# Two-layer transformer with modulation, pooling branch, biased attention, convolution and gated outputs

A Trainium2 kernel in raw Bass, and a series of changes to it. Each change is traced through the code, then its result is given.

PE works through 141 weight slabs; the first twelve run unsplit from `raw`, and later ones are split by ACT into `whi` and by DVE into `wlo`, then multiplied as three products, most of them into the two `Z` banks in turn. `hi_done`, `lo_done`, `pe_half` and `z_free` carry each slab from engine to engine. Beside the slabs, DVE adds modulation units into the two halves of `acc`, Pool clears a half for each piece, PE sums its columns into `O`, and DVE keeps the sums in `mod`, ordered by `ada_done`, `acc_zero`, `mod_sum` and `mod_done`. Attention goes head by head: Pool scales the distance mask, DVE adds it to the scores, ACT takes the exponential, and PE multiplies by the values into `O`. The query square sums are column sums of `T` and `SG`, which PE places in `M` and counts on `qk_stat`.

## The inputs

The reference program's inputs, by name, type and shape:

~~~text
x: float32 [1, 256, 2048]
c: float32 [1, 2048]
norm_g: float32 [2, 2048]
ada_w: float32 [2, 2048, 6144]
ada_b: float32 [2, 6144]
w_out: float32 [2, 2048, 2048]
ev_w_in: float32 [1, 2048, 6144]
pool_w: float32 [1, 4, 256, 256]
pool_scale: float32 [1, 1024]
moba_qn: float32 [1, 128]
moba_kn: float32 [1, 128]
od_w_in: float32 [1, 2048, 7752]
dsa_qn: float32 [1, 128]
dsa_kn: float32 [1, 128]
conv_w: float32 [1, 31, 1024]
conv_b: float32 [1, 1024]
conv_ln_g: float32 [1, 1024]
conv_ln_b: float32 [1, 1024]
~~~

## The kernel

This version passes the check below. Parts that the changes do not touch are left out, as marked.

~~~python
from contextlib import ExitStack
import concourse.bass as bass
from concourse import mybir
F32 = mybir.dt.float32
F32R = mybir.dt.float32r
ALU = mybir.AluOpType
ACT = mybir.ActivationFunctionType
AX_X = mybir.AxisListType.X
P = 128
D_MODEL = 2048
SEQ = 256
HALF = D_MODEL // 2
KC = D_MODEL // P
HC = HALF // P
QT = SEQ // P
EPS = 1e-6
BIG = 2.56e32
NEG_INF = -1e30
DSA_SEL = SEQ // 4
IDX_HEADS = 8
IDX_DIM = 64
CONV_WIDTH = 31
PAD = CONV_WIDTH - 1
KEYS = P + SEQ
U0, Q0, V0, G0, O0 = 0, 8, 24, 32, 48
AB1, QI1, KW1, Q1, V1, G1, O1 = 64, 80, 84, 85, 101, 109, 125
N_SLABS = 141
AHEAD = 2
K0, K1 = Q0 + 8, Q1 + 8
PIECE = 1024
UNITS = D_MODEL // P
GROUP = 4
FIRST = 4 * UNITS
PIECES = [("h", 0, 0), ("h", 0, 1), ("h", 0, 2), ("h", 0, 3), ("h", 1, 0), ("h", 1, 1), ("gate", 0, 0),
          ("gate", 0, 1), ("h", 1, 2), ("h", 1, 3), ("gate", 1, 0), ("gate", 1, 1)]
UNIT_RATES = ((10, 34, 2), (34, 45, 1), (45, 47, 2), (47, 48, 1), (48, 62, 2),
              (62, 70, 1), (70, 72, 2), (110, 111, 2), (112, 113, 2), (115, 117, 1), (121, 125, 1), (125, 132, 2))
H_PIECE = {0: (0, 1, 2, 3), 1: (4, 5, 8, 9)}
GATE = {0: 6, 1: 10}
WIDE = (12, 8)
UNSPLIT = WIDE[0]
C_C = 0
C_NORM = C_C + KC
C_ADAB = C_NORM + 2 * KC
C_PSC = C_ADAB + len(PIECES) * HC
C_QK = C_PSC + HC
C_CW = C_QK + 4
C_CB = C_CW + HC * CONV_WIDTH
C_LG = C_CB + HC
C_LB = C_LG + HC
N_PAR = C_LB + HC
# ... lines 52 to 71 left out
def build(nc, xT, params, pool_w, w_slabs, ada_units, x1_dram, outT):
    ctx = ExitStack()
    with ctx:
        def sb(name, shape, dt=F32):
            return ctx.enter_context(nc.sbuf_tensor(name, shape, dt))
        def sem(name):
            return ctx.enter_context(nc.semaphore(name))
# ... lines 79 to 87 left out
        X = sb("X", [P, KC, SEQ])
        V = sb("V", [P, QT, HALF])
        Y = sb("Y", [P, HC, SEQ])
        U = sb("U", [P, HC, PAD + SEQ])
        T = sb("T", [P, 2, SEQ])
        SG = sb("SG", [P, 2, SEQ])
        SP = sb("SP", [P, 2, KEYS])
        PTs = sb("PTs", [P, 2, KEYS])
        KD = sb("KD", [P, QT, P])
        D = sb("D", [P, KEYS])
        MK = sb("MK", [P, KEYS])
        DS = sb("DS", [P, 2, KEYS])
        ident = sb("ident", [P, P])
        ones = sb("ones", [P, P])
        QI = sb("QI", [P, IDX_HEADS // 2, SEQ])
        KW = sb("KW", [P, SEQ])
        KI = sb("KI", [P, SEQ])
# ... lines 105 to 115 left out
        m8 = sb("m8", [P, QT, 8])
        wi = sb("wi", [P, QT, IDX_HEADS])
        lnh = sb("lnh", [P, 2 * HC])
        qgain = sb("qgain", [P, 2])
        ksum = sb("ksum", [P, QT, HC])
        rc = sb("rc", [P, 16])
        psum = [ctx.enter_context(nc.psum_tensor(f"bank{i}", [P, 512], F32)) for i in range(8)]
        Z, S, PT, O, M, XB = psum[0:2], psum[2:4], psum[4], psum[5], psum[6], psum[7]
        squares = SP[:, 0, 0:SEQ]
        VX = V[:].rearrange("p a (b t) -> p (a b) t", t=SEQ)
        KT = X[:, HC:2 * HC, :].rearrange("p a t -> p (a t)").rearrange("p (q n) -> p q n", q=QT)
        PW = V[:].rearrange("p a (b c) -> p (a b) c", c=512).rearrange("p g (k n) -> p g k n", k=2)
        poolA, poolB = (t[:].rearrange("p a b -> p (a b)")[:, 0:2 * (SEQ + 16)].rearrange("p (c t) -> p c t", c=2)
# ... lines 129 to 136 left out
        z_free = [sem(f"z_free{i}") for i in range(2)]
        ada_done = sem("ada_done")
        acc_zero = sem("acc_zero")
        mod_sum = sem("mod_sum")
        half_sum = sem("half_sum")
        mod_done = sem("mod_done")
        cexp = sem("cexp")
        const = sem("const")
        pool_self = sem("pool_self")
        dve_seq = sem("dve_seq")
        act_seq = sem("act_seq")
        sq_done = sem("sq_done")
        stat_done = sem("stat_done")
# ... lines 150 to 155 left out
        q_read = sem("q_read")
        s_read = sem("s_read")
        xr_done = sem("xr_done")
        h_done = sem("h_done")
        hhi_done = sem("hhi_done")
        hlo_done = sem("hlo_done")
        qk_stat = sem("qk_stat")
        tanh_done = sem("tanh_done")
        gated = sem("gated")
        ghi_done, glo_done = sem("ghi_done"), sem("glo_done")
        gain_ready = sem("gain_ready")
        xr_in = [sem(f"xr_in{i}") for i in range(4)]
        store = [sem(f"store{i}") for i in range(4)]
# ... lines 169 to 181 left out
        N_TAPS = HC * CONV_WIDTH
        block = ctx.enter_context(nc.Block())
        def run(eng, w0, w1, step):
            with eng.Fori(0, (w1 - w0) // 2) as t:
                step(w0, t)
                step(w0 + 1, t)
            if (w1 - w0) % 2:
                step(w1 - 1, None)
        def now(w, t):
            return w if t is None else w + 2 * t
        def unit_slot(n):
# ... lines 193 to 212 left out
        def wide(s):
            return (Z[0], Z[1], S[0], S[1], PT, XB)[s // 2][:, s % 2 * SEQ:(s % 2 + 1) * SEQ]
        def flat(ap):
            return ap.rearrange("p a t -> p (a t)")
        def bank_uses(w, t):
            return w // 2 if t is None else w // 2 + t
        def spare_half(half):
            return Y[:, 4 * half:4 * half + 4, :].rearrange("p a (b n) -> p (a b) n", n=P)
        def load_spare(eng):
            eng.wait_ge(ada_done, FIRST + 4)
            for half in range(2):
                eng.dma_start(spare_half(half), w_slabs[UNSPLIT:UNSPLIT + 1, :, 8 * half:8 * half + 8, :]
# ... lines 225 to 248 left out
        def _(sp):
# ... lines 250 to 252 left out
            def load_units(n, count, t):
                for u in range(count):
                    unit = n + u if t is None else n + u + 4 * t
                    if n >= FIRST:
                        sp.wait_ge(ada_done, unit + 1)
                    elif unit >= 8:
                        sp.wait_ge(ada_done, unit - 3)
                    sp.dma_start(unit_at(n + u), ada_units[bass.ds(unit, 1)].rearrange("a p n -> p (a n)"))\
                      .then_inc(ada_in[unit_slot(n + u)], 16)
            load_units(0, 6, None)
            sp.dma_start(X[:], xT).then_inc(x_in, 16)
            def load_halves(p):
                for n in range(UNITS):
                    unit, half, u = UNITS * p + n, n // 8, n % 8
                    sp.wait_ge(ada_done, unit - 3)
                    sp.dma_start(unit_at(unit).rearrange("p (a n) -> p a n", a=2),
                                 ada_units[UNITS * p + 2 * u:UNITS * p + 2 * u + 2, :,
# ... lines 270 to 281 left out
            load_units(*units_at(12), None)
            def step(w, t):
                load_slab(sp, w + AHEAD, t)
                load_units(*units_at(w), t)
# ... lines 286 to 299 left out
        def _(pool):
            n = [0]
            def own(ins):
                n[0] += 1
                ins.then_inc(pool_self, 1)
                pool.wait_ge(pool_self, n[0])
            pool.memset(acc[:, 0, :], 0.0).then_inc(acc_zero, 1)
            pool.memset(acc[:, 1, :], 0.0).then_inc(acc_zero, 1)
            pool.memset(tab[:], 1.0).then_inc(const, 1)
            pool.memset(ones[:], 1.0).then_inc(const, 1)
            own(pool.memset(ident[:], 0.0))
            pool.affine_select(out=ident[:], in_=ident[:], compare_op=ALU.not_equal, fill=1.0, base=0,
                               pattern=[[-1, P]], channel_multiplier=1).then_inc(const, 1)
            pool.memset(U[:, :, 0:PAD], 0.0).then_inc(const, 1)
            pool.iota(rc[:], pattern=[[1, 16]], base=1, channel_multiplier=0,
                      allow_small_or_imprecise_dtypes=True).then_inc(const, 1)
            for c0, c1, q0 in ((0, P, 0), (P, KEYS, P)):
                own(pool.iota(D[:, c0:c1], pattern=[[1, c1 - c0]], base=-q0, channel_multiplier=-1,
                              allow_small_or_imprecise_dtypes=True))
                own(pool.affine_select(out=D[:, c0:c1], in_=D[:, c0:c1], compare_op=ALU.is_ge, fill=-BIG,
                                       base=q0, pattern=[[-1, c1 - c0]], channel_multiplier=1))
            def clear(piece):
                pool.wait_ge(mod_sum, piece - 1)
                pool.memset(acc[:, piece % 2, :], 0.0).then_inc(acc_zero, 1)
            def slopes(layer, heads=range(HC)):
                mask = D if layer == 0 else MK
                for h in heads:
                    a = HC * layer + h
                    if a >= 2:
                        pool.wait_ge(s_added, a - 1)
                    pool.tensor_scalar(DS[:, a % 2, :], mask[:], 2.0 ** -(h + 1), None, ALU.mult)\
                        .then_inc(ds_ready, 1)
            def load_x(layer, m):
                src = xT if layer == 0 else x1_dram
                if m >= 2:
                    pool.wait_ge(pv_done, HC * (layer + 1))
                    out = VX[:, 4 * (m - 2):4 * (m - 1), :]
                elif layer == 0:
                    pool.wait_ge(d_ready, 4)
                    out = U[:, 4 * m:4 * (m + 1), PAD:PAD + SEQ]
                else:
                    pool.wait_ge(ln_out, HC)
                    out = U[:, 4 * m:4 * (m + 1), PAD:PAD + SEQ]
                pool.dma_start(out, src[:, 4 * m:4 * m + 4, :]).then_inc(xr_in[m], 16)
            def add_square(j):
                pool.wait_ge(sq_done, KC + j + 1)
                if j == 0:
                    own(pool.tensor_copy(squares, T[:, 0, :]))
                else:
                    own(pool.tensor_tensor(squares, squares, T[:, j % 2, :], ALU.add))
                pool.sem_inc(stat_done, 1)
# ... lines 351 to 353 left out
                               X[:, 4 * m:4 * m + 4, :]).then_inc(store[m], 16)
            clear(2)
            clear(3)
            clear(4)
            clear(5)
            pool.dma_start(PW, pool_w).then_inc(pw_in, 16)
            clear(6)
            load_x(0, 0)
            load_x(0, 1)
            slopes(0, range(0, 2))
            clear(7)
            slopes(0, range(2, HC))
            load_x(0, 2)
            load_x(0, 3)
            own(pool.memset(PTs[:, 0, :], 0.0))
            for c0, c1, q0 in ((0, P, 0), (P, KEYS, P)):
                pool.affine_select(out=PTs[:, 0, c0:c1], in_=PTs[:, 0, c0:c1], compare_op=ALU.is_ge,
                                   fill=NEG_INF, base=q0, pattern=[[-1, c1 - c0]],
                                   channel_multiplier=1).then_inc(cm_ready, 1)
            clear(8)
            pool.wait_ge(pt_done, HC)
            add_square(0)
            add_square(1)
            clear(9)
            for m in range(3):
                for j in range(4 * m + 2, 4 * m + 6):
                    add_square(j)
                store_x(0, m)
            clear(10)
            store_x(0, 3)
            clear(11)
            pool.wait_ge(z_free[KW1 % 2], KW1 // 2 + 2)
            pool.dma_start(KI[IDX_DIM:2 * IDX_DIM, :], KW[0:IDX_DIM, :]).then_inc(ki_in, 16)
            pool.wait_ge(mask_ready, 1)
            slopes(1)
            for m in range(4):
                pool.wait_ge(store[m], 16)
            load_x(1, 2)
            load_x(1, 3)
            load_x(1, 0)
            load_x(1, 1)
            for m in range(3):
                store_x(1, m)
            for m in range(3):
                pool.wait_ge(store[m], 32)
        @block.scalar
        def _(act):
            act.sem_inc(pe_half, 4)
            act.sem_inc(hi_done, 2 * UNSPLIT)
            n = [0]
            def own(ins):
                n[0] += 1
                ins.then_inc(act_seq, 1)
                act.wait_ge(act_seq, n[0])
            def hi(w, t, halves=(0, 1)):
                for half in halves:
# ... lines 410 to 415 left out
                    if w >= UNSPLIT + 2:
                        act.wait_ge(pe_half, 2 * now(w, t) + half + 1)
                    act.activation(whi[:, slot], raw[:, slot], ACT.Copy).then_inc(hi_done, 1)
            def product(w, t):
                act.wait_ge(pe_half, 2 * now(w, t) + 2 + 4)
            def root(i, cols):
                act.wait_ge(var_ready, i + 1)
# ... lines 423 to 427 left out
            def full_h(chunks):
                for j in chunks:
# ... lines 430 to 433 left out
                    act.wait_ge(h_done, j + 1)
                    act.activation(hhi[:, j, :], X[:, j, :], ACT.Copy).then_inc(hhi_done, 1)
            def upper_h(layer, chunks):
                for j in chunks:
                    col = shift_col(layer, j)
                    act.wait_ge(xr_done, KC * layer + j + 1)
                    act.activation(hhi[:, j, :], X[:, j, :], ACT.Identity, bias=mod[:, col:col + 1])\
                        .then_inc(hhi_done, 1)
            def step_qk(w, t, q0, kind, layer):
                hi(w + AHEAD, t)
                evict_qk(w, t, q0, kind, layer)
            def evict_qk(w, t, q0, kind, layer):
                product(w, t)
                gain = qgain[:, layer:layer + 1] if kind == "q" else 1.0
                act.activation(X[:, bass.ds(now(w, t) - q0, 1), :].rearrange("p a t -> p (a t)"),
                               Z[w % 2][:, 0:SEQ], ACT.Copy, scale=gain)
                act.activation(T[:, w % 2, :], Z[w % 2][:, 0:SEQ], ACT.Square).then_inc(z_free[w % 2], 1)
            def evict_k(w, k0):
                pair = (w - k0) // 2
                if (w - k0) % 2:
                    product(w, None)
                    bank = Z[(k0 + pair) % 2]
                    act.activation(KT[:, :, 2 * P * pair:2 * P * (pair + 1)],
                                   bank[:].rearrange("p (a b) -> p a b", a=QT), ACT.Copy)
                    if pair:
                        b = (k0 + pair - 1) % 2
                        act.wait_ge(z_free[b], (k0 + 1 - b) // 2 + 1 + 2 * ((pair - 1) // 2 + 1))
                    for n in range(4):
                        q, h = n // 2, 2 * pair + n % 2
                        ins = act.activation(SG[:, q, n % 2 * P:(n % 2 + 1) * P], bank[:, n * P:(n + 1) * P],
                                             ACT.Square, accum_out=ksum[:, q, h:h + 1])
                    ins.then_inc(z_free[(k0 + pair) % 2], 2)
            def evict_v(w, v0, layer):
                pair = (w - v0) // 2
# ... lines 468 to 487 left out
            def attend(layer, i):
                if 0 <= i + 2 < HC:
                    a = HC * layer + i + 2
                    if i + 2 == 0:
                        act.wait_ge(rr_ready, layer + 1)
                    if a:
                        act.wait_ge(kb_done, a)
                    for q in range(QT):
                        col = KC * q + HC + i + 2
                        e = act.activation(KD[:, q, :], KT[:, q, (i + 2) * P:(i + 3) * P], ACT.Copy,
                                           scale=rr[:, col:col + 1])
                    e.then_inc(kdiag, 1)
                if 0 <= i - 1 < HC:
                    a = HC * layer + i - 1
                    act.wait_ge(pt_done, a + 1)
                    if a >= 2:
                        act.wait_ge(pv_done, a - 1)
                    act.activation(PTs[:, a % 2, :], PT[:, 0:KEYS], ACT.Copy).then_inc(pt_copied, 1)
                if 0 <= i - 2 < HC:
                    a = HC * layer + i - 2
                    act.wait_ge(pv_done, a + 1)
                    act.activation(X[:, i - 2, :], O[:, 0:SEQ], ACT.Copy).then_inc(o_copied, 1)
                if 0 <= i < HC:
                    a = HC * layer + i
                    act.wait_ge(max_done, a + 1)
                    for q, (c0, c1) in enumerate(((0, P), (P, KEYS))):
                        e = act.activation(SP[:, a % 2, c0:c1], SP[:, a % 2, c0:c1], ACT.Exp,
                                           bias=nm[:, a % 2, q:q + 1], accum_out=ls[:, a % 2, q:q + 1])
                        e.then_inc(exp_done, 1)
# ... lines 517 to 548 left out
            hi(12, None)
            act.wait_ge(pe_half, 2 * WIDE[0] + 4)
            act.wait_ge(hlo_done, KC)
            for s in range(8):
# ... lines 553 to 557 left out
                if s == 1:
                    hi(13, None)
            for i in range(4):
                act.activation(X[:, i, :], wide(8 + i), ACT.Copy, scale=qgain[:, 0:1])
                act.activation((T, SG)[i // 2][:, i % 2, :], wide(8 + i), ACT.Square).then_inc(q_read, 1)
            hi(14, None)
            act.wait_ge(qk_stat, 4)
            evict_qk(12, None, Q0, "q", 0)
            step_qk(13, None, Q0, "q", 0)
            step_qk(14, None, Q0, "q", 0)
            pool_evict(0)
            step_qk(15, None, Q0, "q", 0)
            for w in range(K0, V0):
# ... lines 571 to 588 left out
            def square_new(j, t):
                w = O0 + j
                act.wait_ge(z_free[w % 2], bank_uses(w, t) + 2)
                act.wait_ge(stat_done, KC + now(j, t) - 1)
                act.activation(T[:, j % 2, :], flat(X[:, bass.ds(now(j, t), 1), :]), ACT.Square)\
                   .then_inc(sq_done, 1)
# ... lines 595 to 629 left out
            for w in (71, 72):
                hi(w, None)
            act.wait_ge(pe_half, 2 * (AB1 + WIDE[1]) + 4)
            for pair in range(4):
                half_a, tanh_b = (T, SG)[pair % 2][:, 0, :], (T, SG)[pair % 2][:, 1, :]
# ... lines 635 to 705 left out
        def _(pe):
# ... lines 707 to 709 left out
            def keep_warm(count, bank=PT):
                for _ in range(count):
                    mm(bank[:, 0:P], ones[:], ident[:], start=True, stop=True)
            def slab(w, t, ahi, alo, gated_last=None, between=None):
                out = Z[w % 2][:, 0:SEQ]
                pe.wait_ge(z_free[w % 2], bank_uses(w, t) + 1)
                for half in range(2):
                    s = half_slot(w, half)
                    pe.wait_ge(lo_done, 2 * now(w, t) + half + 1 + 4)
                    for k in range(8):
                        c = 8 * half + k
                        if gated_last is not None and c >= KC - 2:
                            pe.wait_ge(glo_done, gated_last - KC + c + 1)
                        mm(out, whi[:, s, k, :], ahi[:, c, :], start=(c == 0), stop=False)
                        mm(out, whi[:, s, k, :], alo[:, c, :], start=False, stop=False)
                        last = mm(out, wlo[:, s, k, :], ahi[:, c, :], start=False, stop=(c == KC - 1))
                        if between is not None and c < KC - 1:
                            between(c)
                    last.then_inc(pe_half, 1)
            def slab_both(w, t, gated_last=None, between=None):
                out = Z[w % 2]
                pe.wait_ge(z_free[w % 2], bank_uses(w, t) + 1)
                for half in range(2):
                    s = half_slot(w, half)
                    pe.wait_ge(lo_done, 2 * now(w, t) + half + 1 + 4)
                    for k in range(8):
                        c = 8 * half + k
# ... lines 737 to 767 left out
            def unsplit_chunk(c):
                pe.wait_ge(h_done, c + 1)
                for s in range(WIDE[0]):
                    half, k = (WIDE[0] * c + s) // 8, (WIDE[0] * c + s) % 8
                    slot = half_slot(0, half)
                    if s == 0 or k == 0:
                        pe.wait_ge(raw_in[slot], 16 * half_uses(0, half, None))
                    last = mm(wide(s), raw[:, slot, k, :], X[:, c, :], start=(c == 0 and s % 2 == 0), stop=(c == KC - 1),
                              skip_group_check=True)
                    if k == 7:
                        last.then_inc(pe_half, 1)
            def slab_h(w, t):
                slab(w, t, hhi, hlo)
            def slab_g(w, t):
                slab(w, t, ghi, glo)
            def by_token(bank, chunk, first, last):
# ... lines 784 to 794 left out
                ins.then_inc(spread, 1)
            def reduce_part(p, j, half=False):
                if j == 0 and not half:
                    pe.wait_ge(ada_done, UNITS * (p + 1) + 4)
                    if p >= 1:
                        pe.wait_ge(mod_done, p)
                    if p >= 6:
                        pe.wait_ge(o_copied, HC if p < 10 else 2 * HC)
                ins = mm(O[:, j:j + 1], acc[:, p % 2, j * P:(j + 1) * P], ones[:, 0:1], start=True, stop=True)
                if j == HC - 1:
                    ins.then_inc(mod_sum, 1)
                return ins
            def reduce_piece(p):
                for j in range(HC):
                    reduce_part(p, j)
            def with_piece(p):
                return lambda c: c < HC and reduce_part(p, c)
            def qk_stats(w, t, q0):
                pe.wait_ge(z_free[w % 2], bank_uses(w, t) + 2)
                for q in range(QT):
                    ins = mm(M[:, bass.ds(q * KC + now(w, t) - q0, 1)], T[:, w % 2, q * P:(q + 1) * P],
                             ones[:, 0:1], start=True, stop=True)
                ins.then_inc(qk_stat, 1)
            def pool_product(g):
                if g == 0:
                    pe.wait_ge(pw_in, 16)
                pe.wait_ge(d_ready, g + 1)
                if g:
                    pe.wait_ge(pool_out, 2 * g)
                for o in range(2):
                    for k in range(2):
                        ins = mm(PT[:, o * SEQ:(o + 1) * SEQ], PW[:, g, k, o * P:(o + 1) * P],
                                 Y[:, 2 * g + k, :], start=(k == 0), stop=(k == 1))
                ins.then_inc(pool_mm, 1)
            def slab_v(w, v0, keys=False):
                pair, second = (w - v0) // 2, (w - v0) % 2
                b = (v0 + pair) % 2
                bank = Z[b]
                if not second:
                    pe.wait_ge(z_free[b], (v0 + 1 - b) // 2 + 1 + 2 * (pair // 2))
                for half in range(2):
                    s = half_slot(w, half)
                    pe.wait_ge(lo_done, 2 * w + half + 1 + 4)
                    for k in range(4):
                        c = 8 * second + 4 * half + k
                        upper, lower = flat(whi[:, s, 2 * k:2 * k + 2, :]), flat(wlo[:, s, 2 * k:2 * k + 2, :])
                        if keys:
                            upper, lower = (x[:, s].rearrange("p (a k) n -> p a k n", a=2)[:, :, k, :]
                                            for x in (whi, wlo))
                        for q in range(QT):
                            out, tokens = bank[:, q * SEQ:(q + 1) * SEQ], slice(q * P, (q + 1) * P)
                            if keys:
                                out = out.rearrange("p (a n) -> p a n", a=2)
                            mm(out, hhi[:, c, tokens], upper, start=(c == 0 and q == 0), stop=False,
                               skip_group_check=True)
                            mm(out, hlo[:, c, tokens], upper, start=False, stop=False, skip_group_check=True)
                            last = mm(out, hhi[:, c, tokens], lower, start=False, stop=(c == KC - 1),
                                      skip_group_check=True)
                    last.then_inc(pe_half, 1)
            def attend(layer, v0, w):
# ... lines 855 to 884 left out
                    ins.then_inc(pt_done, 1)
                if 0 <= i - 2 < HC:
                    a, h = HC * layer + i - 2, i - 2
                    pe.wait_ge(pt_copied, a + 1)
                    b = (v0 + h // 2) % 2
                    pe.wait_ge(z_free[b], (v0 + 1 - b) // 2 + 1 + 2 * (h // 4 + 1))
                    pe.wait_ge(mod_done, 6 if layer == 0 else 10)
                    if a:
                        pe.wait_ge(o_copied, a)
                    mm(O[:, 0:SEQ], V[:, 0, h * P:(h + 1) * P], PTs[:, a % 2, 0:SEQ], start=True, stop=False)
                    mm(O[:, P:SEQ], V[:, 1, h * P:(h + 1) * P], PTs[:, a % 2, SEQ:KEYS],
                       start=False, stop=True).then_inc(pv_done, 1)
            def logits(hh):
                c, p0 = hh // 2, IDX_DIM * (hh % 2)
                keys = KW if p0 == 0 else KI
                if hh == 0:
                    pe.wait_ge(z_free[KW1 % 2], KW1 // 2 + 2)
                    pe.wait_ge(s_read, 8)
                if hh == 1:
                    pe.wait_ge(ki_in, 16)
                if hh >= 2:
                    pe.wait_ge(relu, hh - 1)
                mm(S[hh % 2][:, 0:P], QI[p0:p0 + IDX_DIM, c, 0:P], keys[p0:p0 + IDX_DIM, 0:P],
                   start=True, stop=True)
                mm(S[hh % 2][:, P:KEYS], QI[p0:p0 + IDX_DIM, c, P:SEQ], keys[p0:p0 + IDX_DIM, :],
                   start=True, stop=True).then_inc(logit, 1)
            pe.wait_ge(const, 3)
            for i in range(KC):
                x_stat(i)
            halved = (2, 3)
            def reduce_half(p, half):
                pe.wait_ge(ada_done, UNITS * p + 8 * (half + 1) + 4)
                if not half:
                    pe.wait_ge(mod_done, p)
                for j in range(4 * half, 4 * half + 4):
                    ins = reduce_part(p, j, half=True)
# ... lines 921 to 935 left out
            unsplit_chunk(13)
            pe.wait_ge(ada_done, UNITS * 4 + 4)
            for j in range(4, HC):
                reduce_part(3, j)
            keep_warm(6, M)
            unsplit_chunk(14)
            unsplit_chunk(15)
            def slab_stat(q0):
                def step(w, t):
                    slab_h(w, t)
                    qk_stats(w - 1, t, q0)
                return step
            slab_h(12, None)
            for i in range(4):
                pe.wait_ge(q_read, i + 1)
                for q in range(QT):
                    ins = mm(M[:, q * KC + i:q * KC + i + 1], (T, SG)[i // 2][:, i % 2, q * P:(q + 1) * P],
                             ones[:, 0:1], start=True, stop=True)
                ins.then_inc(qk_stat, 1)
            slab_h(13, None)
            qk_stats(12, None, Q0)
            slab_stat(Q0)(14, None)
            pool_product(0)
            slab_stat(Q0)(15, None)
            for w in range(K0, V0):
                slab_v(w, K0, keys=True)
                if w == K0:
                    qk_stats(w - 1, None, Q0)
                if w < K0 + 2:
                    pool_product(w - K0 + 1)
                if w == 20:
                    reduce_piece(4)
            for w in range(V0, G0 + 5):
                if w == V0 + 4:
                    reduce_piece(5)
                if w < G0:
                    slab_v(w, V0)
                else:
                    slab_h(w, None)
                if w == V0:
                    pool_product(3)
                attend(0, V0, w)
            run(pe, 37, 42, slab_h)
            slab(42, None, hhi, hlo, between=with_piece(6))
            run(pe, 43, O0, slab_h)
            pe.wait_ge(glo_done, KC - 2)
            slab(48, None, ghi, glo, KC)
            slab_g(49, None)
            slab(50, None, ghi, glo, between=with_piece(7))
            run(pe, 51, AB1, slab_g)
            pe.wait_ge(stat_done, 2 * KC - 2)
            by_token(M, squares, True, False)
            x_stat(2 * KC - 2)
            for j in range(4):
                reduce_part(8, j)
            x_stat(2 * KC - 1)
# ... lines 992 to 1003 left out
            slab_h(85, None)
            pe.wait_ge(z_free[KW1 % 2], KW1 // 2 + 2)
            for q in range(QT):
                ins = nc.tensor.transpose(XB[:, q * P:(q + 1) * P], KW[:, q * P:(q + 1) * P], ident[:])
            ins.then_inc(wt_done, 1)
            for w in range(86, K1):
                slab_stat(Q1)(w, None)
                logits(w - 86)
            for w in range(K1, V1):
                slab_v(w, K1, keys=True)
                if w == K1:
                    qk_stats(w - 1, None, Q1)
                    logits(w - 86)
            for w in range(V1, 117):
                if w < G1:
                    slab_v(w, V1)
                elif w == 113:
                    pe.wait_ge(ln_sq, 1)
# ... lines 1022 to 1028 left out
                    pe.wait_ge(conv_seq, N_TAPS)
                    for j in range(HC):
                        ins = mm(XB[:, 0:SEQ], ones[:], Y[:, j, :], start=(j == 0), stop=(j == HC - 1))
                    ins.then_inc(mean_mm, 1)
                if w == 114:
                    spread_token(2)
            run(pe, 117, 124, slab_h)
            slab(124, None, hhi, hlo, between=with_piece(10))
            pe.wait_ge(glo_done, 2 * KC - 2)
            slab_both(125, None, 2 * KC)
            run(pe, 126, 133, slab_both)
            slab_both(133, None, between=with_piece(11))
            run(pe, 134, N_SLABS, slab_both)
        @block.vector
        def _(dve):
            n = [0]
            def seq(ins):
                n[0] += 1
                ins.then_inc(dve_seq, 1)
            def settle():
                dve.wait_ge(dve_seq, n[0])
            def lo(w, t, halves=(0, 1)):
                for half in halves:
                    s = half_slot(w, half)
                    dve.wait_ge(hi_done, 2 * now(w, t) + half + 1)
                    source = spare_half(half) if w == UNSPLIT else raw[:, s]
                    dve.tensor_tensor(wlo[:, s], source, whi[:, s].bitcast(F32), ALU.subtract)\
                        .then_inc(lo_done, 1)
            def add_units(first, count, t):
                for u in range(count):
# ... lines 1059 to 1061 left out
                    dve.wait_ge(ada_in[unit_slot(first + u)], 16 * unit_uses(first + u, t))
                    dve.wait_ge(ada_done, unit + 4)
                    dve.scalar_tensor_tensor(acc[:, p % 2, :], unit_at(first + u), cact[:, bass.ds(k, 1)],
                                             acc[:, p % 2, :], ALU.mult, ALU.add).then_inc(ada_done, 1)
            def units(w, t):
                first, count = units_at(w)
                if count:
                    if t is None and first % UNITS == 0:
                        dve.wait_ge(acc_zero, first // UNITS + 1)
                    add_units(first, count, t)
            def half_units(first, count):
                for unit in range(first, first + count):
# ... lines 1074 to 1076 left out
                    dve.wait_ge(ada_in[unit_slot(unit)], 16 * unit_uses(unit, None))
                    dve.wait_ge(ada_done, unit + 4)
                    seq(dve.scalar_tensor_tensor(out, unit_at(unit)[:, 0:half], cact[:, k:k + 1], out,
                                                 ALU.mult, ALU.add))
                    settle()
                    dve.scalar_tensor_tensor(out, unit_at(unit)[:, half:], cact[:, k + 1:k + 2], out,
                                             ALU.mult, ALU.add).then_inc(ada_done, 1)
            def keep_cols(p, c0, c1):
                return dve.tensor_tensor(mod[:, p * HC + c0:p * HC + c1], O[:, c0:c1],
                                         par[:, C_ADAB + p * HC + c0:C_ADAB + p * HC + c1], ALU.add)
            def keep_piece(p, first=0):
                dve.wait_ge(mod_sum, p + 1)
                keep_cols(p, first, HC).then_inc(mod_done, 1)
            def gain_cols(layer, g, h0, h1):
                p, j = H_PIECE[layer][g], GROUP * g + 2 * h0
                col = C_NORM + KC * layer + j
                scales = mod[:, p * HC + 4 * h0:p * HC + 4 * h1].rearrange("p (h c) -> p h c", c=4)[:, :, 0:2]
                out, gain = (a.rearrange("p (h c) -> p h c", c=2) for a in (
                    hgain[:, j:j + 2 * (h1 - h0)], par[:, col:col + 2 * (h1 - h0)]))
                return dve.scalar_tensor_tensor(out, scales, 1.0, gain, ALU.add, ALU.mult)
            def make_gain(layer, g, h0=0):
                dve.wait_ge(mod_done, H_PIECE[layer][g] + 1)
                gain_cols(layer, g, h0, 2).then_inc(gain_ready, 1)
            def rsqrt(i, cols, src, count, keys=None):
                a, s, r, y = (st[:, k, 0:cols] for k in (0, 1, 2, 3))
                if keys is not None:
                    parts = a.rearrange("p (q n) -> p q n", q=QT)
                    seq(dve.tensor_scalar(parts[:, :, HC:KC], keys, 1.0 / count, EPS, ALU.mult, ALU.add))
                    a, src = parts[:, :, 0:HC], src.rearrange("p (q n) -> p q n", q=QT)[:, :, 0:HC]
                    settle()
                dve.tensor_scalar(a, src, 1.0 / count, EPS, ALU.mult, ALU.add).then_inc(var_ready, 1)
                a = st[:, 0, 0:cols]
                dve.wait_ge(root_done, i + 1)
                seq(dve.reciprocal(r, s))
                settle()
                seq(dve.tensor_tensor(y, r, r, ALU.mult))
                settle()
                seq(dve.scalar_tensor_tensor(st[:, 4, 0:cols], y, -0.5, a, ALU.mult, ALU.mult))
                settle()
                seq(dve.scalar_tensor_tensor(rr[:, 0:cols], st[:, 4, 0:cols], 1.5, r, ALU.add, ALU.mult))
                settle()
# ... lines 1118 to 1129 left out
            def lower_h(layer, j):
# ... lines 1131 to 1137 left out
                dve.scalar_tensor_tensor(hlo[:, j, :], X[:, j, :], mod[:, col:col + 1],
                                         hhi[:, j, :].bitcast(F32), ALU.add, ALU.subtract).then_inc(hlo_done, 1)
            def make_h(layer, chunks, lead=2):
                for i in range(len(chunks) + lead):
# ... lines 1142 to 1145 left out
            def gate(w, t, g0, layer):
# ... lines 1147 to 1151 left out
                dve.scalar_tensor_tensor(SG[:, w % 2, :], T[:, w % 2, :], 1.0, Z[w % 2][:, 0:SEQ],
                                         ALU.add, ALU.mult).then_inc(z_free[w % 2], 1)
                if src is X and t is None:
                    dve.wait_ge(o_copied, i + 1 - HC * (1 + layer) if layer == 0 else HC + (w - g0) + 1)
                dve.wait_ge(z_free[w % 2], bank_uses(w, t) + 2)
                dve.scalar_tensor_tensor(SG[:, w % 2, :], flat(src[:, bass.ds(j, 1), :]), factor,
                                         SG[:, w % 2, :], ALU.mult, ALU.mult).then_inc(gated, 1)
            def split_gated(w, t, g0, layer):
                c = now(w, t) - g0
# ... lines 1161 to 1164 left out
            def add_x(w, t, o0, layer):
                j = now(w, t) - o0
                second, seg = (w - o0) // HC, (w - o0) % HC
                dve.wait_ge(pe_half, 2 * now(w, t) + 2 + 4)
                gcol = GATE[layer] * HC
                seg = seg if t is None else seg + 2 * t
# ... lines 1171 to 1205 left out
            def attend(layer, i):
                if 0 <= i + 1 < HC:
                    a = HC * layer + i + 1
                    dve.wait_ge(kb_done, a + 1)
                    dve.tensor_scalar(KT[:, :, (i + 1) * P:(i + 2) * P],
                                      M[:, 0:SEQ].rearrange("p (q n) -> p q n", q=QT),
                                      par[:, C_QK + 2 * layer + 1:C_QK + 2 * layer + 2], None,
                                      ALU.mult).then_inc(kmul, 1)
                if 0 <= i < HC:
                    a = HC * layer + i
                    dve.wait_ge(scored, a + 1)
                    dve.wait_ge(ds_ready, a + 1)
                    if a >= 2:
                        dve.wait_ge(pt_done, a - 1)
                    for q, (c0, c1) in enumerate(((0, P), (P, KEYS))):
                        ins = dve.scalar_tensor_tensor(SP[:, a % 2, c0:c1], S[a % 2][:, c0:c1],
                                                       rr[:, KC * q + i:KC * q + i + 1], DS[:, a % 2, c0:c1],
                                                       ALU.mult, ALU.add)
                        if q:
                            ins.then_inc(s_added, 1)
                        else:
                            seq(ins)
                if 0 <= i < HC:
                    settle()
                    dve.wait_ge(s_added, a0(layer, i) + 1)
                    for q, (c0, c1) in enumerate(((0, P), (P, KEYS))):
                        ins = dve.tensor_reduce(nm[:, i % 2, q:q + 1], SP[:, i % 2, c0:c1], AX_X, ALU.max,
                                                negate=True)
                        if q:
                            ins.then_inc(max_done, 1)
                        else:
                            seq(ins)
# ... lines 1238 to 1328 left out
            plain(12, None)
            dve.wait_ge(z_free[0], WIDE[0] // 2 + 1)
            pool_branch(0)
            plain(13, None)
            dve.wait_ge(z_free[1], WIDE[0] // 2 + 1)
            pool_branch(1)
            run(dve, 14, 16, plain)
# ... lines 1336 to 1344 left out
            run(dve, 22, V0, plain)
            def attention_step(w, v0, g0, layer, more=None):
                i = w - v0 - 3
                lo(w + AHEAD, None, (0,))
                divide(layer, i - 1)
                if w == v0:
                    dve.wait_ge(qk_stat, HC * (layer + 1))
                    for b in range(2):
                        dve.wait_ge(z_free[b], (v0 + 1 - b) // 2 + 1)
                    rsqrt(2 * layer + 1, 2 * KC, M[:, 0:2 * KC], P, ksum[:])
                    dve.sem_inc(rr_ready, 1)
                attend(layer, i)
                units(w, None)
                lo(w + AHEAD, None, (1,))
                if w > g0:
                    split_gated(w - 1, None, g0, layer)
# ... lines 1361 to 1366 left out
            def step_g(g0, layer):
                def step(w, t):
                    plain(w, t)
                    split_gated(w - 1, t, g0, layer)
                    gate(w, t, g0, layer)
# ... lines 1372 to 1376 left out
            def step_o(o0, layer):
                def step(w, t):
                    last = w + AHEAD >= N_SLABS
                    if not last:
                        lo(w + AHEAD, t, (0,))
                    units(w, t)
                    add_x(w, t, o0, layer)
                    if not last:
                        lo(w + AHEAD, t, (1,))
                return step
            split_gated(O0 - 1, None, G0, 0)
            dve.wait_ge(mod_done, GATE[0] + 1)
            dve.wait_ge(xr_in[0], 16)
            step_o(O0, 0)(48, None)
# ... lines 1391 to 1395 left out
            run(dve, 52, 56, step_o(O0, 0))
            dve.wait_ge(mod_done, GATE[0] + 2)
            dve.wait_ge(xr_in[2], 16)
            step_o(O0, 0)(56, None)
# ... lines 1400 to 1538 left out
def kernel(**inputs):
# ... lines 1540 to 1559 left out
    def by_token(v):
        return v.reshape(HC // 2, 2, P, KC, P).transpose(0, 2, 3, 1, 4).reshape(HC // 2, P, 2, KC, P)\
            .transpose(0, 2, 1, 3, 4).reshape(HC, P, KC, P)
    def wide(first):
        return first.transpose(2, 0, 1, 3).reshape(len(first), KC, P, P).transpose(0, 2, 1, 3)
# ... lines 1565 to 1594 left out
    args = [nc.dram_tensor(name, a.shape, F32, kind="ExternalInput").ap() for name, a in arrays.items()]
    args.append(nc.dram_tensor("x1_dram", (P, KC, SEQ), F32, kind="Internal").ap())
    args.append(nc.dram_tensor("outT", (P, KC, SEQ), F32, kind="ExternalOutput").ap())
# ... lines 1598 to 1602 left out
~~~

## The check

Each version is built for the chip and then run in the instruction-level simulator with its race detector on. The run must end, and the outputs must be finite and agree with the reference within bounds. A version can fail by a data race (a PSUM bank conflict among them), a semaphore race, a deadlock, NaN or inf, wrong values, a read of memory that it has not written, or a refusal by the build. The simulator fills memory that was never written with NaN and refuses most reads of bytes that still belong to an earlier tile.

## Change 1, to the kernel above

~~~diff
--- before.py
+++ after.py
@@ -119,6 +119,7 @@
         qgain = sb("qgain", [P, 2])
         ksum = sb("ksum", [P, QT, HC])
         rc = sb("rc", [P, 16])
+        qsum = sb("qsum", [P, 2, QT, HC])
         psum = [ctx.enter_context(nc.psum_tensor(f"bank{i}", [P, 512], F32)) for i in range(8)]
         Z, S, PT, O, M, XB = psum[0:2], psum[2:4], psum[4], psum[5], psum[6], psum[7]
         squares = SP[:, 0, 0:SEQ]
@@ -159,7 +160,7 @@
         h_done = sem("h_done")
         hhi_done = sem("hhi_done")
         hlo_done = sem("hlo_done")
-        qk_stat = sem("qk_stat")
+        q_sum = sem("q_sum")
         tanh_done = sem("tanh_done")
         gated = sem("gated")
         ghi_done, glo_done = sem("ghi_done"), sem("glo_done")
@@ -321,6 +322,10 @@
             def clear(piece):
                 pool.wait_ge(mod_sum, piece - 1)
                 pool.memset(acc[:, piece % 2, :], 0.0).then_inc(acc_zero, 1)
+            def q_stats(layer, h, squared):
+                own(pool.partition_all_reduce(squared, squared, P, bass.bass_isa.ReduceOp.add))
+                for q in range(QT):
+                    pool.dma_start(qsum[:, layer, q, h:h + 1], squared[0:1, q * P:(q + 1) * P]).then_inc(q_sum, 16)
             def slopes(layer, heads=range(HC)):
                 mask = D if layer == 0 else MK
                 for h in heads:
@@ -357,6 +362,12 @@
             clear(4)
             clear(5)
             pool.dma_start(PW, pool_w).then_inc(pw_in, 16)
+            for h in range(4):
+                pool.wait_ge(q_read, h + 1)
+                q_stats(0, h, (T, SG)[h // 2][:, h % 2, :])
+            for w in range(WIDE[0], K0):
+                pool.wait_ge(z_free[w % 2], w // 2 + 2)
+                q_stats(0, w - Q0, T[:, w % 2, :])
             clear(6)
             load_x(0, 0)
             load_x(0, 1)
@@ -384,6 +395,9 @@
             clear(11)
             pool.wait_ge(z_free[KW1 % 2], KW1 // 2 + 2)
             pool.dma_start(KI[IDX_DIM:2 * IDX_DIM, :], KW[0:IDX_DIM, :]).then_inc(ki_in, 16)
+            for w in range(Q1, K1):
+                pool.wait_ge(z_free[w % 2], w // 2 + 2)
+                q_stats(1, w - Q1, T[:, w % 2, :])
             pool.wait_ge(mask_ready, 1)
             slopes(1)
             for m in range(4):
@@ -447,6 +461,10 @@
                 gain = qgain[:, layer:layer + 1] if kind == "q" else 1.0
                 act.activation(X[:, bass.ds(now(w, t) - q0, 1), :].rearrange("p a t -> p (a t)"),
                                Z[w % 2][:, 0:SEQ], ACT.Copy, scale=gain)
+                h = w - q0
+                if h >= (4 if layer == 0 else 2):
+                    done = h - 1 if layer or h > 5 else 2
+                    act.wait_ge(q_sum, 16 * QT * (HC * layer + done))
                 act.activation(T[:, w % 2, :], Z[w % 2][:, 0:SEQ], ACT.Square).then_inc(z_free[w % 2], 1)
             def evict_k(w, k0):
                 pair = (w - k0) // 2
@@ -561,7 +579,6 @@
                 act.activation(X[:, i, :], wide(8 + i), ACT.Copy, scale=qgain[:, 0:1])
                 act.activation((T, SG)[i // 2][:, i % 2, :], wide(8 + i), ACT.Square).then_inc(q_read, 1)
             hi(14, None)
-            act.wait_ge(qk_stat, 4)
             evict_qk(12, None, Q0, "q", 0)
             step_qk(13, None, Q0, "q", 0)
             step_qk(14, None, Q0, "q", 0)
@@ -809,12 +826,6 @@
                     reduce_part(p, j)
             def with_piece(p):
                 return lambda c: c < HC and reduce_part(p, c)
-            def qk_stats(w, t, q0):
-                pe.wait_ge(z_free[w % 2], bank_uses(w, t) + 2)
-                for q in range(QT):
-                    ins = mm(M[:, bass.ds(q * KC + now(w, t) - q0, 1)], T[:, w % 2, q * P:(q + 1) * P],
-                             ones[:, 0:1], start=True, stop=True)
-                ins.then_inc(qk_stat, 1)
             def pool_product(g):
                 if g == 0:
                     pe.wait_ge(pw_in, 16)
@@ -940,27 +951,13 @@
             keep_warm(6, M)
             unsplit_chunk(14)
             unsplit_chunk(15)
-            def slab_stat(q0):
-                def step(w, t):
-                    slab_h(w, t)
-                    qk_stats(w - 1, t, q0)
-                return step
             slab_h(12, None)
-            for i in range(4):
-                pe.wait_ge(q_read, i + 1)
-                for q in range(QT):
-                    ins = mm(M[:, q * KC + i:q * KC + i + 1], (T, SG)[i // 2][:, i % 2, q * P:(q + 1) * P],
-                             ones[:, 0:1], start=True, stop=True)
-                ins.then_inc(qk_stat, 1)
             slab_h(13, None)
-            qk_stats(12, None, Q0)
-            slab_stat(Q0)(14, None)
+            slab_h(14, None)
             pool_product(0)
-            slab_stat(Q0)(15, None)
+            slab_h(15, None)
             for w in range(K0, V0):
                 slab_v(w, K0, keys=True)
-                if w == K0:
-                    qk_stats(w - 1, None, Q0)
                 if w < K0 + 2:
                     pool_product(w - K0 + 1)
                 if w == 20:
@@ -1007,12 +1004,11 @@
                 ins = nc.tensor.transpose(XB[:, q * P:(q + 1) * P], KW[:, q * P:(q + 1) * P], ident[:])
             ins.then_inc(wt_done, 1)
             for w in range(86, K1):
-                slab_stat(Q1)(w, None)
+                slab_h(w, None)
                 logits(w - 86)
             for w in range(K1, V1):
                 slab_v(w, K1, keys=True)
                 if w == K1:
-                    qk_stats(w - 1, None, Q1)
                     logits(w - 86)
             for w in range(V1, 117):
                 if w < G1:
@@ -1102,7 +1098,7 @@
                 if keys is not None:
                     parts = a.rearrange("p (q n) -> p q n", q=QT)
                     seq(dve.tensor_scalar(parts[:, :, HC:KC], keys, 1.0 / count, EPS, ALU.mult, ALU.add))
-                    a, src = parts[:, :, 0:HC], src.rearrange("p (q n) -> p q n", q=QT)[:, :, 0:HC]
+                    a = parts[:, :, 0:HC]
                     settle()
                 dve.tensor_scalar(a, src, 1.0 / count, EPS, ALU.mult, ALU.add).then_inc(var_ready, 1)
                 a = st[:, 0, 0:cols]
@@ -1348,10 +1344,10 @@
                 lo(w + AHEAD, None, (0,))
                 divide(layer, i - 1)
                 if w == v0:
-                    dve.wait_ge(qk_stat, HC * (layer + 1))
+                    dve.wait_ge(q_sum, 16 * QT * HC * (layer + 1))
                     for b in range(2):
                         dve.wait_ge(z_free[b], (v0 + 1 - b) // 2 + 1)
-                    rsqrt(2 * layer + 1, 2 * KC, M[:, 0:2 * KC], P, ksum[:])
+                    rsqrt(2 * layer + 1, 2 * KC, qsum[:, layer, :, :], P, ksum[:])
                     dve.sem_inc(rr_ready, 1)
                 attend(layer, i)
                 units(w, None)
~~~

The change takes the query square sums from PE matmuls into `M` to Pool, which runs `partition_all_reduce` in place and copies rows by DMA into `qsum`, all counted on `q_sum`. Two things are to be checked: whether each `q_sum` count awaited in `evict_qk` proves that the DMAs reading that `T` slot have landed, and whether `evict_k` writes `SG` only after Pool's DMAs have read it.

`q_stats` issues two DMAs per head, each adding 16 to the one `q_sum`, so a head is worth 32. `evict_qk` for slab 12 has h = 4 and `done` = 2, and waits for 64, meant as heads 0 and 1, before its Square rewrites `T[:, 0, :]`. Apart from `own`, Pool holds heads 2 and 3 back only by `pool.wait_ge(q_read, h + 1)`, and ACT raises `q_read` to 4 before it reaches slab 12. `own` waits for the all-reduce, never for a DMA, so eight DMAs worth 128 can be in flight. The Trainium skill's "DMA: Bandwidth & Descriptors" says that DMAs sharing a semaphore fill each other's count. Heads 1 and 2 can supply the 64 while head 0's row in `T[:, 0, :]` is unread: the wait proves nothing.

`SG` holds heads 2 and 3. The last `q_sum` wait before `evict_k` is slab 15's, 192 for heads 0 to 5. Apart from `own`, head 6 needs only slab 14's `z_free`, so DMAs worth 224 may be out, and this place breaks too. ACT's queue meets slab 12's wait first.

Verdict: it fails with a semaphore race.

Result: the version failed with a semaphore race.

~~~text
SemaphoreRace: Activation (I-1468) waits for semaphore $146 q_sum >= 64, which can be met by Pool (I-1053) (incremented it to 16), Pool (I-1054) (incremented it to 32), Pool (I-1058) (incremented it to 48), Pool (I-1059) (incremented it to 64) and also by Pool (I-1058) (incremented it to 48), Pool (I-1059) (incremented it to 64), Pool (I-1063) (incremented it to 80), Pool (I-1064) (incremented it to 96): on hardware the wait may pass after either.
~~~

## Change 2, to the kernel above

~~~diff
--- before.py
+++ after.py
@@ -37,6 +37,7 @@
               (62, 70, 1), (70, 72, 2), (110, 111, 2), (112, 113, 2), (115, 117, 1), (121, 125, 1), (125, 132, 2))
 H_PIECE = {0: (0, 1, 2, 3), 1: (4, 5, 8, 9)}
 GATE = {0: 6, 1: 10}
+ON_PE, ON_POOL = (0, 1, 2, 3, 8, 9), (4, 5, 6, 7, 10, 11)
 WIDE = (12, 8)
 UNSPLIT = WIDE[0]
 C_C = 0
@@ -119,6 +120,7 @@
         qgain = sb("qgain", [P, 2])
         ksum = sb("ksum", [P, QT, HC])
         rc = sb("rc", [P, 16])
+        sums = sb("sums", [P, len(ON_POOL), HC])
         psum = [ctx.enter_context(nc.psum_tensor(f"bank{i}", [P, 512], F32)) for i in range(8)]
         Z, S, PT, O, M, XB = psum[0:2], psum[2:4], psum[4], psum[5], psum[6], psum[7]
         squares = SP[:, 0, 0:SEQ]
@@ -140,6 +142,7 @@
         mod_sum = sem("mod_sum")
         half_sum = sem("half_sum")
         mod_done = sem("mod_done")
+        col_sum = sem("col_sum")
         cexp = sem("cexp")
         const = sem("const")
         pool_self = sem("pool_self")
@@ -318,8 +321,18 @@
                               allow_small_or_imprecise_dtypes=True))
                 own(pool.affine_select(out=D[:, c0:c1], in_=D[:, c0:c1], compare_op=ALU.is_ge, fill=-BIG,
                                        base=q0, pattern=[[-1, c1 - c0]], channel_multiplier=1))
+            def sum_piece(p):
+                i = ON_POOL.index(p)
+                pool.wait_ge(ada_done, UNITS * (p + 1) + 4)
+                own(pool.partition_all_reduce(acc[:, p % 2, :], acc[:, p % 2, :], P, bass.bass_isa.ReduceOp.add))
+                for j in range(HC):
+                    pool.dma_start(sums[:, i, j:j + 1], acc[0:1, p % 2, j * P:(j + 1) * P]).then_inc(col_sum, 16)
             def clear(piece):
-                pool.wait_ge(mod_sum, piece - 1)
+                p = piece - 2
+                if p in ON_PE:
+                    pool.wait_ge(mod_sum, ON_PE.index(p) + 1)
+                else:
+                    pool.wait_ge(col_sum, 16 * HC * (ON_POOL.index(p) + 1))
                 pool.memset(acc[:, piece % 2, :], 0.0).then_inc(acc_zero, 1)
             def slopes(layer, heads=range(HC)):
                 mask = D if layer == 0 else MK
@@ -357,10 +370,12 @@
             clear(4)
             clear(5)
             pool.dma_start(PW, pool_w).then_inc(pw_in, 16)
+            sum_piece(4)
             clear(6)
             load_x(0, 0)
             load_x(0, 1)
             slopes(0, range(0, 2))
+            sum_piece(5)
             clear(7)
             slopes(0, range(2, HC))
             load_x(0, 2)
@@ -370,11 +385,13 @@
                 pool.affine_select(out=PTs[:, 0, c0:c1], in_=PTs[:, 0, c0:c1], compare_op=ALU.is_ge,
                                    fill=NEG_INF, base=q0, pattern=[[-1, c1 - c0]],
                                    channel_multiplier=1).then_inc(cm_ready, 1)
+            sum_piece(6)
             clear(8)
+            sum_piece(7)
+            clear(9)
             pool.wait_ge(pt_done, HC)
             add_square(0)
             add_square(1)
-            clear(9)
             for m in range(3):
                 for j in range(4 * m + 2, 4 * m + 6):
                     add_square(j)
@@ -392,6 +409,8 @@
             load_x(1, 3)
             load_x(1, 0)
             load_x(1, 1)
+            sum_piece(10)
+            sum_piece(11)
             for m in range(3):
                 store_x(1, m)
             for m in range(3):
@@ -798,8 +817,8 @@
                     pe.wait_ge(ada_done, UNITS * (p + 1) + 4)
                     if p >= 1:
                         pe.wait_ge(mod_done, p)
-                    if p >= 6:
-                        pe.wait_ge(o_copied, HC if p < 10 else 2 * HC)
+                    if p >= 8:
+                        pe.wait_ge(o_copied, HC)
                 ins = mm(O[:, j:j + 1], acc[:, p % 2, j * P:(j + 1) * P], ones[:, 0:1], start=True, stop=True)
                 if j == HC - 1:
                     ins.then_inc(mod_sum, 1)
@@ -963,11 +982,7 @@
                     qk_stats(w - 1, None, Q0)
                 if w < K0 + 2:
                     pool_product(w - K0 + 1)
-                if w == 20:
-                    reduce_piece(4)
             for w in range(V0, G0 + 5):
-                if w == V0 + 4:
-                    reduce_piece(5)
                 if w < G0:
                     slab_v(w, V0)
                 else:
@@ -975,14 +990,10 @@
                 if w == V0:
                     pool_product(3)
                 attend(0, V0, w)
-            run(pe, 37, 42, slab_h)
-            slab(42, None, hhi, hlo, between=with_piece(6))
-            run(pe, 43, O0, slab_h)
+            run(pe, 37, O0, slab_h)
             pe.wait_ge(glo_done, KC - 2)
             slab(48, None, ghi, glo, KC)
-            slab_g(49, None)
-            slab(50, None, ghi, glo, between=with_piece(7))
-            run(pe, 51, AB1, slab_g)
+            run(pe, 49, AB1, slab_g)
             pe.wait_ge(stat_done, 2 * KC - 2)
             by_token(M, squares, True, False)
             x_stat(2 * KC - 2)
@@ -1032,13 +1043,10 @@
                     ins.then_inc(mean_mm, 1)
                 if w == 114:
                     spread_token(2)
-            run(pe, 117, 124, slab_h)
-            slab(124, None, hhi, hlo, between=with_piece(10))
+            run(pe, 117, 125, slab_h)
             pe.wait_ge(glo_done, 2 * KC - 2)
             slab_both(125, None, 2 * KC)
-            run(pe, 126, 133, slab_both)
-            slab_both(133, None, between=with_piece(11))
-            run(pe, 134, N_SLABS, slab_both)
+            run(pe, 126, N_SLABS, slab_both)
         @block.vector
         def _(dve):
             n = [0]
@@ -1082,10 +1090,14 @@
                     dve.scalar_tensor_tensor(out, unit_at(unit)[:, half:], cact[:, k + 1:k + 2], out,
                                              ALU.mult, ALU.add).then_inc(ada_done, 1)
             def keep_cols(p, c0, c1):
-                return dve.tensor_tensor(mod[:, p * HC + c0:p * HC + c1], O[:, c0:c1],
+                source = O if p in ON_PE else sums[:, ON_POOL.index(p), :]
+                return dve.tensor_tensor(mod[:, p * HC + c0:p * HC + c1], source[:, c0:c1],
                                          par[:, C_ADAB + p * HC + c0:C_ADAB + p * HC + c1], ALU.add)
             def keep_piece(p, first=0):
-                dve.wait_ge(mod_sum, p + 1)
+                if p in ON_PE:
+                    dve.wait_ge(mod_sum, ON_PE.index(p) + 1)
+                else:
+                    dve.wait_ge(col_sum, 16 * HC * (ON_POOL.index(p) + 1))
                 keep_cols(p, first, HC).then_inc(mod_done, 1)
             def gain_cols(layer, g, h0, h1):
                 p, j = H_PIECE[layer][g], GROUP * g + 2 * h0
~~~

The change moves the column sums of pieces 4 to 7, 10 and 11 from PE to Pool, through `sum_piece`, `sums` and `col_sum`, and places `clear(9)` earlier. Two things are to be checked: whether Pool's new order of waits forms no cycle with DVE, ACT and PE, and whether each `col_sum` count awaited in `keep_piece` proves that its own piece has landed.

`sum_piece(p)` waits for `ada_done` at 16(p + 1) + 4, the threshold PE's `reduce_part` awaited, so each `keep_piece(p)` already stands behind those adds on DVE. By `UNIT_RATES`, pieces 4 to 7 end at slabs 17, 25, 33 and 47, and 10 and 11 at 122 and 131. Slopes 0 and 1 precede `sum_piece(5)`; head 2 needs its slope only at slab 29. `sum_piece(5)` precedes the `pv_done` wait, so `mod_done` can reach 6. `clear(8)` serves slab 48 and stands before `sum_piece(7)`, which needs slab 47; `add_square(0)` serves squares from slab 48 on. Only stores follow `sum_piece(11)`. No wait points back.

A piece adds 8 * 16 = 128 to `col_sum`. `clear(6)` to `clear(9)` await 128, 256, 384 and 512 before the next piece's DMAs are issued. Only 10 and 11 have no clear between. Piece 11's DMAs follow unit 191 of slab 131, while `gcol` is column 80, piece 10's gate, from slab 125's `add_x`; the wait for 640 comes earlier on DVE's queue. 768 is the total.

Verdict: it passes the check.

Result: the version passed the check.

## Change 3, on top of change 2

~~~diff
--- before.py
+++ after.py
@@ -826,8 +826,6 @@
             def reduce_piece(p):
                 for j in range(HC):
                     reduce_part(p, j)
-            def with_piece(p):
-                return lambda c: c < HC and reduce_part(p, c)
             def qk_stats(w, t, q0):
                 pe.wait_ge(z_free[w % 2], bank_uses(w, t) + 2)
                 for q in range(QT):
@@ -907,7 +905,7 @@
                     pe.wait_ge(pt_copied, a + 1)
                     b = (v0 + h // 2) % 2
                     pe.wait_ge(z_free[b], (v0 + 1 - b) // 2 + 1 + 2 * (h // 4 + 1))
-                    pe.wait_ge(mod_done, 6 if layer == 0 else 10)
+                    pe.wait_ge(mod_done, 4 if layer == 0 else 10)
                     if a:
                         pe.wait_ge(o_copied, a)
                     mm(O[:, 0:SEQ], V[:, 0, h * P:(h + 1) * P], PTs[:, a % 2, 0:SEQ], start=True, stop=False)
~~~

The change deletes the helper `with_piece` and lowers layer 0's wait on `mod_done` ahead of the value matmuls into `O` from 6 to 4. Two things are to be checked: whether no code that remains calls `with_piece`, and whether `mod_done` at 4 proves that DVE has read every piece sum placed in `O` before those matmuls overwrite it.

The kernel above called `with_piece` at slabs 42, 50, 124 and 133. In the version it starts from, those slabs lie inside `run(pe, 37, O0, slab_h)`, `run(pe, 49, AB1, slab_g)`, `run(pe, 117, 125, slab_h)` and `run(pe, 126, N_SLABS, slab_both)`, whose steps pass no `between`. No printed line names the helper any more, so nothing printed is left unresolved.

`reduce_part` places sums in columns 0 to 7 of `O` for the `ON_PE` pieces alone: 0 to 3 ahead of layer 0's attention, 8 and 9 after it. `keep_cols` takes pieces 4 to 7 from `sums`, not from `O`. Each `keep_piece` adds one to `mod_done` when its read completes. In the kernel above `reduce_part` for piece 4 waited for `mod_done` at 4, so DVE's `keep_piece(4)` stands behind those of 0 to 3. The first four increments are therefore the four reads of `O` that matter. Piece 8 enters `O` only at `mod_done` 8 and `o_copied` 8, after ACT has copied out all eight heads, and layer 1 still waits for 10, which covers pieces 8 and 9.

Verdict: it passes the check.

Result: the version passed the check.

## Change 4, to the kernel above

~~~diff
--- before.py
+++ after.py
@@ -119,6 +119,7 @@
         qgain = sb("qgain", [P, 2])
         ksum = sb("ksum", [P, QT, HC])
         rc = sb("rc", [P, 16])
+        qsum = sb("qsum", [P, 2, QT, HC])
         psum = [ctx.enter_context(nc.psum_tensor(f"bank{i}", [P, 512], F32)) for i in range(8)]
         Z, S, PT, O, M, XB = psum[0:2], psum[2:4], psum[4], psum[5], psum[6], psum[7]
         squares = SP[:, 0, 0:SEQ]
@@ -159,7 +160,7 @@
         h_done = sem("h_done")
         hhi_done = sem("hhi_done")
         hlo_done = sem("hlo_done")
-        qk_stat = sem("qk_stat")
+        q_sum = [sem(f"q_sum{i}") for i in range(4)]
         tanh_done = sem("tanh_done")
         gated = sem("gated")
         ghi_done, glo_done = sem("ghi_done"), sem("glo_done")
@@ -321,6 +322,10 @@
             def clear(piece):
                 pool.wait_ge(mod_sum, piece - 1)
                 pool.memset(acc[:, piece % 2, :], 0.0).then_inc(acc_zero, 1)
+            def q_stats(layer, h, squared, home):
+                own(pool.partition_all_reduce(squared, squared, P, bass.bass_isa.ReduceOp.add))
+                for q in range(QT):
+                    pool.dma_start(qsum[:, layer, q, h:h + 1], squared[0:1, q * P:(q + 1) * P]).then_inc(q_sum[home], 16)
             def slopes(layer, heads=range(HC)):
                 mask = D if layer == 0 else MK
                 for h in heads:
@@ -357,6 +362,12 @@
             clear(4)
             clear(5)
             pool.dma_start(PW, pool_w).then_inc(pw_in, 16)
+            for h in range(4):
+                pool.wait_ge(q_read, h + 1)
+                q_stats(0, h, (T, SG)[h // 2][:, h % 2, :], h)
+            for w in range(WIDE[0], K0):
+                pool.wait_ge(z_free[w % 2], w // 2 + 2)
+                q_stats(0, w - Q0, T[:, w % 2, :], w % 2)
             clear(6)
             load_x(0, 0)
             load_x(0, 1)
@@ -455,6 +466,9 @@
                     bank = Z[(k0 + pair) % 2]
                     act.activation(KT[:, :, 2 * P * pair:2 * P * (pair + 1)],
                                    bank[:].rearrange("p (a b) -> p a b", a=QT), ACT.Copy)
+                    if k0 == K0 and not pair:
+                        act.wait_ge(q_sum[2], 16 * QT)
+                        act.wait_ge(q_sum[3], 16 * QT)
                     if pair:
                         b = (k0 + pair - 1) % 2
                         act.wait_ge(z_free[b], (k0 + 1 - b) // 2 + 1 + 2 * ((pair - 1) // 2 + 1))
@@ -561,7 +575,6 @@
                 act.activation(X[:, i, :], wide(8 + i), ACT.Copy, scale=qgain[:, 0:1])
                 act.activation((T, SG)[i // 2][:, i % 2, :], wide(8 + i), ACT.Square).then_inc(q_read, 1)
             hi(14, None)
-            act.wait_ge(qk_stat, 4)
             evict_qk(12, None, Q0, "q", 0)
             step_qk(13, None, Q0, "q", 0)
             step_qk(14, None, Q0, "q", 0)
@@ -809,12 +822,6 @@
                     reduce_part(p, j)
             def with_piece(p):
                 return lambda c: c < HC and reduce_part(p, c)
-            def qk_stats(w, t, q0):
-                pe.wait_ge(z_free[w % 2], bank_uses(w, t) + 2)
-                for q in range(QT):
-                    ins = mm(M[:, bass.ds(q * KC + now(w, t) - q0, 1)], T[:, w % 2, q * P:(q + 1) * P],
-                             ones[:, 0:1], start=True, stop=True)
-                ins.then_inc(qk_stat, 1)
             def pool_product(g):
                 if g == 0:
                     pe.wait_ge(pw_in, 16)
@@ -940,27 +947,13 @@
             keep_warm(6, M)
             unsplit_chunk(14)
             unsplit_chunk(15)
-            def slab_stat(q0):
-                def step(w, t):
-                    slab_h(w, t)
-                    qk_stats(w - 1, t, q0)
-                return step
             slab_h(12, None)
-            for i in range(4):
-                pe.wait_ge(q_read, i + 1)
-                for q in range(QT):
-                    ins = mm(M[:, q * KC + i:q * KC + i + 1], (T, SG)[i // 2][:, i % 2, q * P:(q + 1) * P],
-                             ones[:, 0:1], start=True, stop=True)
-                ins.then_inc(qk_stat, 1)
             slab_h(13, None)
-            qk_stats(12, None, Q0)
-            slab_stat(Q0)(14, None)
+            slab_h(14, None)
             pool_product(0)
-            slab_stat(Q0)(15, None)
+            slab_h(15, None)
             for w in range(K0, V0):
                 slab_v(w, K0, keys=True)
-                if w == K0:
-                    qk_stats(w - 1, None, Q0)
                 if w < K0 + 2:
                     pool_product(w - K0 + 1)
                 if w == 20:
@@ -1007,12 +1000,11 @@
                 ins = nc.tensor.transpose(XB[:, q * P:(q + 1) * P], KW[:, q * P:(q + 1) * P], ident[:])
             ins.then_inc(wt_done, 1)
             for w in range(86, K1):
-                slab_stat(Q1)(w, None)
+                slab_h(w, None)
                 logits(w - 86)
             for w in range(K1, V1):
                 slab_v(w, K1, keys=True)
                 if w == K1:
-                    qk_stats(w - 1, None, Q1)
                     logits(w - 86)
             for w in range(V1, 117):
                 if w < G1:
@@ -1102,7 +1094,7 @@
                 if keys is not None:
                     parts = a.rearrange("p (q n) -> p q n", q=QT)
                     seq(dve.tensor_scalar(parts[:, :, HC:KC], keys, 1.0 / count, EPS, ALU.mult, ALU.add))
-                    a, src = parts[:, :, 0:HC], src.rearrange("p (q n) -> p q n", q=QT)[:, :, 0:HC]
+                    a = parts[:, :, 0:HC]
                     settle()
                 dve.tensor_scalar(a, src, 1.0 / count, EPS, ALU.mult, ALU.add).then_inc(var_ready, 1)
                 a = st[:, 0, 0:cols]
@@ -1348,10 +1340,11 @@
                 lo(w + AHEAD, None, (0,))
                 divide(layer, i - 1)
                 if w == v0:
-                    dve.wait_ge(qk_stat, HC * (layer + 1))
+                    for home, uses in enumerate((3 + 4 * layer, 3 + 4 * layer, 1, 1)):
+                        dve.wait_ge(q_sum[home], 16 * QT * uses)
                     for b in range(2):
                         dve.wait_ge(z_free[b], (v0 + 1 - b) // 2 + 1)
-                    rsqrt(2 * layer + 1, 2 * KC, M[:, 0:2 * KC], P, ksum[:])
+                    rsqrt(2 * layer + 1, 2 * KC, qsum[:, layer, :, :], P, ksum[:])
                     dve.sem_inc(rr_ready, 1)
                 attend(layer, i)
                 units(w, None)
~~~

The change moves the query square sums from PE to Pool, with DMAs into `qsum` counted on four `q_sum` semaphores, one per slot of `T` and `SG`. Two things are to be checked: whether the `q_sum` counts that `attention_step` awaits match the DMAs issued per slot in each layer, and whether `evict_qk` writes a `T` slot only after Pool's DMAs have read it.

A head is two DMAs of 16, so 32. In layer 0 heads 0 to 3 go to homes 0 to 3, and slabs 12 to 15 to homes 0, 1, 0, 1: 96, 96, 32, 32, which is what `attention_step` awaits. In layer 1 it awaits 7 * 32 = 224 on homes 0 and 1, yet Pool contains no `q_stats(1, ...)` call. The count stays at 96 and DVE would stop at slab 101.

An earlier fault comes at slab 12. The first Square of the `q_read` loop writes `T[:, 0, :]` for head 0, and `evict_qk(12, None, Q0, "q", 0)` writes the same slot. The removed `act.wait_ge(qk_stat, 4)` tied ACT to PE matmuls that had themselves awaited `q_read`. The waits that remain between the two Squares are those of `hi(14, None)` and of `product`, which awaits `pe_half` at 30, raised by slab products and not by any reader of `T`. So the second write to `T` has no wait covering the first, nor Pool's in-place all-reduce and DMAs of that slot, and on a chip head 4's squares could enter head 0's sum. ACT meets this long before slab 101.

Verdict: it fails with a data race.

Result: the version failed with a data race.

~~~text
RaceCondition: Single-core race (core 0)
WRITE(T) without proper synchronization with prior op WRITE(T) which is Activation instruction #89, but this WRITE is only synchronized with Activation instructions through #79.
Prior Instruction I-1412 : ACT Activation out=[dt.float32@T_set:[[512, 128], [1, 256]]] in=[dt.float32@bank4_set:[[512, 128], [1, 256]], 0, 1, 0] func=ActivationFunctionType.Square  update:S[q_read]++1
Current Instruction I-1427 : ACT Activation out=[dt.float32@T_set:[[512, 128], [1, 256]]] in=[dt.float32@bank0_set:[[512, 128], [1, 256]], 0, 1, 0] func=ActivationFunctionType.Square  update:S[z_free0]++1
~~~
